# A change to a kernel

A Trainium2 kernel in raw Bass. Each change is traced through the code before it is run; then its result is given, and at the end why.

## The inputs

From the reference program:

~~~python
D_MODEL = 1024
BATCH = 1
SEQ = 1024
DEPTH = 2
CTX_LEN = 256
GRID_W = 64
N_MIXERS = 3
ROPE_BASE = 10000.0
EPS = 1e-6
BLOCK = 128
A_HEADS = 16
A_KV_HEADS = 4
A_GROUP = A_HEADS // A_KV_HEADS
A_HEAD_DIM = D_MODEL // A_HEADS
A_WIDTH = A_HEADS * A_HEAD_DIM
A_KV_WIDTH = A_KV_HEADS * A_HEAD_DIM
A_IN = 2 * A_WIDTH + 2 * A_KV_WIDTH
WINDOW = 128
B_HEADS = 16
B_NOPE = 64
B_ROPE = 32
B_V = 64
B_Q_LORA = D_MODEL // 2
B_KV_LORA = D_MODEL // 4
B_WIDTH = B_HEADS * B_V
B_IN = B_Q_LORA + B_KV_LORA + B_ROPE + B_WIDTH
C_INNER = 2 * D_MODEL
C_HEAD_DIM = 64
C_HEADS = C_INNER // C_HEAD_DIM
C_GROUPS = 4
C_HPG = C_HEADS // C_GROUPS
C_STATE = 128
C_CONV_K = 3
C_CHUNK = 128
C_CONV_DIM = C_INNER + 2 * C_GROUPS * C_STATE
C_IN = C_INNER + C_CONV_DIM + 2 * C_HEADS
DT_MIN = 1e-3
DT_MAX = 1e-1
F32 = jnp.float32
PLE_DIM = 256
RET_HEADS = 4
RET_HEAD_DIM = 128
SB_HEADS = 4
SB_HEAD_DIM = 128
RET_WIDTH = RET_HEADS * RET_HEAD_DIM
SB_WIDTH = SB_HEADS * SB_HEAD_DIM
def setup_inputs(seed=0):
    out = dict(first_inputs(seed))
    for name, value in second_inputs(seed + 1).items():
        if name != "x":
            out[name + "_2"] = value
    return out
def setup_inputs(seed=0):
    import zlib
    import numpy as np
    out = dict(_drawn_inputs(seed))
    spreads = {}
    factors = {'ctx': 3.677,
     'ada_b': 6.358,
     'norm_g': 8.0,
     'a_sink': 8.0,
     'b_q_norm': 8.0,
     'b_w_uq': 3.401,
     'b_kv_norm': 8.0,
     'rwkv_w1_2': 21.515,
     'rwkv_w2_2': 8.0,
     'rwkv_a0_2': 4.103,
     'rwkv_a1_2': 3.935,
     'rwkv_a2_2': 3.957,
     'rwkv_lnx_bias_2': 8.0}
    for name, (base, spread) in spreads.items():
        noise = np.random.default_rng([zlib.crc32(name.encode()), seed]).standard_normal(out[name].shape)
        drawn = base * np.exp(spread * noise) if base else spread * noise
        out[name] = __import__('jax').numpy.asarray(drawn.astype(out[name].dtype))
    for name, factor in factors.items():
        out[name] = (out[name] * factor).astype(out[name].dtype)
    return out
~~~

## The kernel

This version passes the check below. Parts that the changes do not touch are left out, as marked.

~~~python
import math
from contextlib import ExitStack, contextmanager
import numpy as np
import concourse.bass as bass
from concourse import mybir
from concourse.alu_op_type import AluOpType as ALU
F32 = mybir.dt.float32
ACT = mybir.ActivationFunctionType
AX = mybir.AxisListType
P = 128
D = 1024
KD = D // P
CTX_TILES, X_TILES = 2, 8
ALL_TILES = CTX_TILES + X_TILES
BANK = 512
# ... lines 16 to 47 left out
    half = R_DIM // 2
# ... lines 49 to 88 left out
class Steps:
# ... lines 90 to 101 left out
    def end(self):
# ... lines 103 to 108 left out
    def load(self, sp, names=None):
# ... lines 110 to 122 left out
class Ahead:
    def __init__(self, nc, mem, name, core, x, bank, gain, shift, rows, final=None):
# ... lines 125 to 127 left out
        self.stat = mem.enter_context(nc.sbuf_tensor(f"{name}_stat", [P, 2], F32))
# ... lines 129 to 163 left out
class Front:
    def __init__(self, nc, mem, name, core, gain, shift, psum, one_row=False, hT=None):
# ... lines 166 to 168 left out
        self.xn = mem.enter_context(nc.sbuf_tensor(f"{name}_xn", [P, D], F32))
        self.junk = self.xn if one_row else mem.enter_context(nc.sbuf_tensor(f"{name}_squares", [P, D], F32))
        self.hT = mem.enter_context(nc.sbuf_tensor(f"{name}_hT", [P, KD, P], F32)) if hT is None else hT
        self.stat = mem.enter_context(nc.sbuf_tensor(f"{name}_stat", [P, 2], F32))
        self.stat_steps = nc.alloc_semaphore(f"{name}_stat_steps")
        self.xn_made = nc.alloc_semaphore(f"{name}_xn_made")
        self.xT_made = nc.alloc_semaphore(f"{name}_xT_made")
        self.hT_made = nc.alloc_semaphore(f"{name}_hT_made")
# ... lines 177 to 212 left out
class Core:
    def __init__(self, nc, mem):
        self.x = mem.enter_context(nc.sbuf_tensor("x_rows", [P, ALL_TILES, D], F32))
        self.ident = mem.enter_context(nc.sbuf_tensor("ident", [P, P], F32))[:, :]
# ... lines 217 to 222 left out
        self.hT = mem.enter_context(nc.sbuf_tensor("columns", [P, KD, P], F32))[:, :, :]
# ... lines 224 to 237 left out
        last = pe.matmul(bank[thin_rows(k % THIN), 0:n], left[:, :, k], right[:, k, :], start=(k < THIN), stop=(k + THIN >= KD))
# ... lines 239 to 356 left out
class LaterModulation:
    WIDTH = 256
    PER = 256 // P
    CHUNKS = [(0, c) for c in range(8, 12)] + [(1, c) for c in range(12)]
# ... lines 361 to 363 left out
        self.core, self.a, self.rows_out = core, a, rows_out
# ... lines 365 to 369 left out
        self.stored = [sem(f"stored{k}") for k in range(2)]
# ... lines 371 to 442 left out
    uu, tt = halves(u), halves(tmp)
# ... lines 444 to 449 left out
def window_qkv(nc, core, a, qT, kT, v, w_q, q_in, x_in, hT, hT_dram, mask, mask_in, sink_rows, sink_in):
    name = "wq"
    NT, H, KV = ALL_TILES, A_HEADS, A_KV * A_DIM
    with ExitStack() as mem:
# ... lines 454 to 467 left out
        with nc.Block() as block:
# ... lines 469 to 511 left out
            def _(dve):
# ... lines 513 to 518 left out
                def columns(i):
                    dve.wait_ge(xT_made, i)
                    if i >= 2:
                        dve.wait_ge(kv_made, i - 1)
                        dve.wait_ge(hT_stored[i % 2], (i // 2) * 16)
                    h = hT[i % 2]
                    tt(h, xT_banks.rearrange("p (k t) -> p k t", k=KD), fan(core.gain[:, 0, cond(i), :], P), ALU.mult).then_inc(hT_steps, 1)
                    dve.wait_ge(hT_steps, (i - 1) * 2 + 1)
                    tt(h, h, fan(core.shift[:, 0, cond(i), :], P), ALU.add).then_inc(hT_steps, 1)
                split = lambda t, heads: t.rearrange("p h (a s f) -> p h a s f", a=2, s=2)
# ... lines 529 to 787 left out
def gate_and_project(nc, core, name, o, o_from, tiles, weights, late, columns, gate_rows, next_tile, next_gain, next_shift, following, later=None, final=None):
    with ExitStack() as mem:
# ... lines 790 to 795 left out
        gate_in, g_made, silu_made, og_made, ogT_made, ogT_read, y_made, y_steps = (
            nc.alloc_semaphore(f"{name}_{n}") for n in (
# ... lines 798 to 812 left out
        Y_STEPS = 2
        CHUNKS = 0 if later is None else len(later.CHUNKS)
# ... lines 815 to 1058 left out
def latent_gate_and_project(nc, core, o, w_gate, w_gate_in, t1, first_in, w_later, hT, hT_dram, w_out, gate_row, final, following):
    name = "lg"
    PAIRS = X_TILES // 2
    J = 2 * PAIRS
    with ExitStack() as mem:
# ... lines 1064 to 1070 left out
        (b22_in, pair1_in, pair2_in, pair3_in, gate_in, wo_in, scaled, t1_made, t2_made, t3_made, t4_made, silu12_made, silu22_made, silu21_made,
         og11_made, og12_made, og22_made, og21_made, ogT_made, ogT_read, x11_made, x12_made, x22_made, x21_made) = (
            nc.alloc_semaphore(f"{name}_{n}") for n in (
# ... lines 1074 to 1298 left out
def latent_projections(nc, core, a, q_dram, qr_dram, k_dram, kr_dram, v_dram, hT, hT_dram, w_cq, w_cq_in, pair0, pair0_in):
# ... lines 1300 to 1329 left out
    with ExitStack() as mem:
# ... lines 1331 to 1351 left out
        with nc.Block() as block:
            @block.sync
            def _(sp):
# ... lines 1355 to 1378 left out
                X = slice(CTX_TILES * P, ALL_TILES * P)
# ... lines 1380 to 1507 left out
            def _(dve):
# ... lines 1509 to 1514 left out
                def columns(i):
                    cond = 1 if is_ctx(i) else 0
                    dve.wait_ge(xT_made, i)
                    if i >= 2:
                        dve.wait_ge(c_made, i - 1)
                        dve.wait_ge(hT_stored[i % 2], (i // 2) * 16)
                    h = hT[i % 2]
                    tt(h, xT_banks.rearrange("p (k t) -> p k t", k=KD), fan(core.gain[:, 1, cond, :], P), ALU.mult).then_inc(hT_steps, 1)
                    dve.wait_ge(hT_steps, (i - 1) * 2 + 1)
                    tt(h, h, fan(core.shift[:, 1, cond, :], P), ALU.add).then_inc(hT_steps, 1)
# ... lines 1525 to 1670 left out
def latent_attention(nc, core, q_dram, qr_dram, k_dram, kr_dram, v_dram, o, pair0, prefetch):
# ... lines 1672 to 1677 left out
    CHUNKS = [slice(c, min(c + BANK, K)) for c in range(0, K, BANK)]
# ... lines 1679 to 1681 left out
    with ExitStack() as mem:
# ... lines 1683 to 1691 left out
        kr_in, s_made, top_made, neg_made, p_made, pT_made, o_made, oT_moved, back_made, inverse_made, back_read = (
            nc.alloc_semaphore(f"{name}_{n}") for n in (
# ... lines 1694 to 2072 left out
def stick_projections(nc, core, a, weights, hT_dram, o, qT, kT, v):
    name = "sp"
    H, W = R_HEADS, R_HEADS * R_DIM
    LAST, CHUNK = X_TILES - 1, X_TILES // 2
    order = [LAST] + list(range(LAST))
    with ExitStack() as mem:
        hT = mem.enter_context(nc.sbuf_tensor(f"{name}_hT", [P, KD, CHUNK * P], F32))
        w_v, w_g, w_q, w_k = (weights.at[f"w{n}"] for n in range(4))
        hT_in = [nc.alloc_semaphore(f"{name}_hT_in{t}") for t in range(CHUNK)]
        zv_made, zg_made, v_moved, g_moved, turned_made, turned_moved = (
            nc.alloc_semaphore(f"{name}_{n}") for n in ("zv_made", "zg_made", "v_moved", "g_moved", "turned_made", "turned_moved"))
        v_banks, g_banks, turned_banks = [core.banks(n) for n in range(2)], [core.banks(2 + n) for n in range(2)], [core.banks(4 + n) for n in range(4)]
        turns = [(c, h, which) for c in range(2) for h in range(H) for which in range(2)]
        columns = lambda t: slice(t % CHUNK * P, (t % CHUNK + 1) * P)
# ... lines 2087 to 2148 left out
def stick_breaking(nc, core, a, o, qT, kT, v, room, prefetch):
    name = "sk"
    H, N = R_HEADS, X_TILES * P
    SCALE = R_DIM ** -0.5
    CHUNK, ROWS = BANK // P, 3
# ... lines 2154 to 2157 left out
    with ExitStack() as mem:
# ... lines 2159 to 2162 left out
        (mask_in, z_made, soft_steps, relu_made, summed, arg_made, w_made, turned, moved, pv_done, o_read) = (
            nc.alloc_semaphore(f"{name}_{n}") for n in (
# ... lines 2165 to 2277 left out
def project_and_gate(nc, core, a, name, layer, o_row, weights, other, places, t4, p_rows, pT_all, rows=None, heads_in=None, last=None, final=None, following=None):
    PD = 2
    PB = 2 * BANK // (PD * P)
    PAIRS = X_TILES // 2
    J = 2 * PAIRS
    with ExitStack() as mem:
# ... lines 2284 to 2291 left out
        (p_in, o_first_in, o_rest_in, turned, turned_read, t1_made, t2_made, t3_made, t4_made, p_turned, p_moved, pp_made, pp_read,
         sig_made, out_made, x11_made, x12_made, x22_made, x21_made) = (
            nc.alloc_semaphore(f"{name}_{n}") for n in (
# ... lines 2295 to 2306 left out
        if final is not None:
            gain, stat = final[2], sb("stat", [P, 2])
            squares = final[3]
            gain_in, stat_steps, normed, stored = (nc.alloc_semaphore(f"{name}_{n}") for n in ("gain_in", "stat_steps", "normed", "stored"))
        with nc.Block() as block:
# ... lines 2312 to 2434 left out
            def _(dve):
                def t_1(j):
                    b11, _, _, b12 = weights_of(j)
                    dve.tensor_tensor(b12, b12, b11, ALU.subtract).then_inc(t1_made, 1)
                def t_2(j):
                    _, _, b22, t1 = weights_of(j)
# ... lines 2441 to 2527 left out
            def _(pe):
                def turn(j, n):
# ... lines 2530 to 2540 left out
                    src = x(i) if q >= 0 else o_row(i)
                    for k in range(KD):
                        end = pe.transpose(turn_banks(j, n)[:, k * P:(k + 1) * P], src[:, k * P:(k + 1) * P], core.ident)
                    end.then_inc(turned, 1)
                def turn_p(n):
# ... lines 2546 to 2551 left out
                    for t in range(PB):
                        for k in range(PD):
                            at = (t * PD + k) * P
                            end = pe.transpose(p_banks[:, at:at + P], p_rows[:, n * PB + t, k * P:(k + 1) * P], core.ident)
                    end.then_inc(p_turned, 1)
                def gate(m):
# ... lines 2558 to 2564 left out
                    for k in range(PD):
                        end = pe.matmul(pp_bank(m), pT_all[:, i, k * P:(k + 1) * P], wp[:, k, half * BANK:(half + 1) * BANK], start=k == 0, stop=k == PD - 1)
# ... lines 2567 to 2578 left out
                for j in range(J):
                    _, _, b22, t1 = weights_of(j)
# ... lines 2581 to 2583 left out
                    seven.pe_5(pe, j, t1)
# ... lines 2585 to 2607 left out
                        gate(4 * q + 3)
                    if j + 1 < J:
                        seven.pe_2(pe, j + 1, pair_set(j + 1)[0], weights_of(j + 1)[1])
# ... lines 2611 to 2618 stand in the diff
    KEY_STEPS = 6
    def __init__(self, nc, mem, core, a, raw, room):
        sb = lambda n, shape: mem.enter_context(nc.sbuf_tensor(f"rs_{n}", shape, F32))
        quarter = lambda n: [room[f"w{n}"][:, 2 * r:2 * r + 2, :].rearrange("p k n -> p (k n)") for r in range(4)]
        self.core, self.a, self.raw = core, a, raw
        self.r, self.kk, self.sw, self.e1 = quarter(2)
        self.e2, self.e00, self.k0, self.b0 = quarter(3)
        self.v0, self.t1, self.k_k, self.k_a = quarter(0)
# ... lines 2627 to 2629 left out
        self.norm, self.bonus = sb("norm", [P, W_HEADS]), sb("bonus", [P, 2, W_HEADS])
        self.q = {n: nc.alloc_semaphore(f"rs_{n}") for n in self.SIGNALS}
        self.kb_in, self.v_in = ([nc.alloc_semaphore(f"rs_{n}{s}") for s in range(2)] for n in ("kb_in", "v_in"))
    def split(self, t):
        return t.rearrange("p (h d) -> p h d", h=W_HEADS)
    def borrow(self, rows):
        self.first_t1, self.first_k_k, self.first_k_a, self.first_r_k = rows
        self.sum_banks = [self.core.banks(4 + c) for c in range(2)]
    def sp_constants(self, sp):
        sp.dma_start(self.decay_upto[:, :], self.a["decay_upto"]).then_inc(self.q["upto_in"], 16)
    def sp_rows(self, sp):
        first = slice(0, P)
        sp.dma_start(self.k0, self.raw[1][first, :]).then_inc(self.kb_in[0], 16)
        sp.dma_start(self.b0, self.raw[5][first, :]).then_inc(self.kb_in[0], 16)
        sp.dma_start(self.sw, self.raw[4][first, :]).then_inc(self.q["sw_in"], 16)
        sp.dma_start(self.r, self.raw[0][first, :]).then_inc(self.q["r_in"], 16)
    def sp_gains(self, sp, places):
        a = self.a
        for dst, src in zip(places, (a["rwkv_k_k_2"][0], a["rwkv_k_a_2"][0], a["rwkv_r_k_2"][0].rearrange("h d -> (h d)"))):
# ... lines 2649 to 2660 left out
        act.activation(self.first_t1, self.b0, ACT.Identity, bias=self.minus_one[:, :]).then_inc(q["less_one"], 1)
# ... lines 2662 to 2665 left out
        act.activation(self.e2, self.core.banks(4, 2), ACT.Exp, scale=-1.0).then_inc(q["L_moved"], 1)
# ... lines 2667 to 2669 left out
    def act_norms(self, act):
        q = self.q
        act.wait_ge(q["ss_steps"], 2)
        act.activation(self.norm[:, :], self.norm[:, :], ACT.Ln).then_inc(q["ln_made"], 1)
        act.wait_ge(q["ln_made"], 1)
        act.activation(self.norm[:, :], self.norm[:, :], ACT.Exp, scale=-0.5).then_inc(q["rnorm_made"], 1)
        act.wait_ge(q["sw_in"], 16)
        act.activation(self.e00, self.sw, ACT.Exp, scale=math.exp(-0.5)).then_inc(q["own_decay"], 1)
    def dve_keys(self, dve):
        q, tt, k, kk, t1 = self.q, dve.tensor_tensor, self.k0, self.kk, self.first_t1
        dve.wait_ge(q["keys_in"], 3 * 16)
        dve.wait_ge(self.kb_in[0], 32)
        tt(kk, k, self.first_k_k, ALU.mult).then_inc(q["kk_made"], 1)
        dve.wait_ge(q["less_one"], 1)
        tt(t1, t1, self.first_k_a, ALU.mult).then_inc(q["key_steps"], 1)
        dve.wait_ge(q["key_steps"], 1)
        tt(t1, t1, k, ALU.mult).then_inc(q["key_steps"], 1)
        dve.wait_ge(q["kk_made"], 1)
        dve.wait_ge(q["key_steps"], 2)
        tt(k, k, t1, ALU.add).then_inc(q["key_steps"], 1)
    def dve_sums(self, dve):
        q = self.q
        dve.wait_ge(q["kk_squared"], 1)
        dve.tensor_reduce(self.norm[:, :], self.split(self.e00), AX.X, ALU.add).then_inc(q["ss_steps"], 1)
        dve.wait_ge(q["ss_steps"], 1)
        dve.tensor_scalar(self.norm[:, :], self.norm[:, :], 1e-24, None, ALU.max).then_inc(q["ss_steps"], 1)
    def dve_scaled(self, dve):
        q, tt, b, kk = self.q, dve.tensor_tensor, self.b0, self.kk
        dve.wait_ge(q["rnorm_made"], 1)
# ... lines 2699 to 2724 stand in the diff
    R, K, V, G, W, A = range(6)
    STREAMS = (K, R, V, G)
    J = len(STREAMS) * PAIRS
    LOW_TILES = {0: (0, 1, 2), 1: (3, 4, 5), 2: (6, 7)}
    with ExitStack() as mem:
        sb = lambda n, shape: mem.enter_context(nc.sbuf_tensor(f"{name}_{n}", shape, F32))
        hT, mixed, squares = sb("hT", [P, KD, 1 + NT * P]), sb("mixed", [P, 2, KD, 2 * P]), sb("squares", [P, D])
        t2, t3, t4 = (sb(f"t{n}", [P, HK, BANK])[:, :, :] for n in (2, 3, 4))
        norm_columns, mu, stat = sb("norm_columns", [P, KD]), sb("mu", [P, 6, KD]), sb("stat", [P, 2])
# ... lines 2734 to 2742 left out
        s11, s12, s22, s21 = (quads[:, n, :] for n in range(4))
        flat = hT[:, :, :].rearrange("p k t -> p (k t)")
        scan.borrow([flat[:, n * D:(n + 1) * D] for n in range(4)])
# ... lines 2746 to 2755 stand in the diff
        pair_set = lambda j: [mixed[:, j % 2, :, n * P:(n + 1) * P] for n in range(2)]
        letter = {K: "k", R: "r", V: "v", G: "g"}
        stream = lambda j: STREAMS[j // PAIRS]
        halves_of = lambda j: [weights.at[f"{letter[stream(j)]}{n}"] for n in range(2)]
        arrived_of = lambda j: [weights.arrived[f"{letter[stream(j)]}{n}"] for n in range(2)]
# ... lines 2761 to 2767 left out
        with nc.Block() as block:
            @block.sync
            def _(sp):
                sp.dma_start(norm_columns[:, :], columns_of(a["norm_gain_2"][1]), allow_slow_non_contiguous=True).then_inc(small_in, 16)
                for n in range(6):
                    sp.dma_start(mu[:, n, :], columns_of(a["odd_mu_2"][0, n]), allow_slow_non_contiguous=True).then_inc(mu_in, 16)
                for m, (down, up, bias) in enumerate((("rwkv_w1_2", "rwkv_w2_2", "rwkv_w0_2"), ("rwkv_a1_2", "rwkv_a2_2", "rwkv_a0_2"))):
                    sp.dma_start(w_down[:, m, :, :], weight_blocks(a[down][0])).then_inc(lora_in, 16)
                    sp.dma_start(w_up[0:LO, m, :], a[up][0]).then_inc(lora_in, 16)
                    sp.dma_start(w_up[LO:LO + 1, m, :], a[bias][0].unsqueeze(0)).then_inc(lora_in, 16)
                scan.sp_constants(sp)
# ... lines 2779 to 2785 stand in the diff
                for j in range(J):
                    gated = stream(j) == G
                    q = j % PAIRS + 1
                    lows = [(i, m) for i in LOW_TILES.get(j, ()) for m in range(2)]
                    store(j, seven.c11_read, j + 1, s11, 0, 0, stored11)
                    for i, m in lows[0:2]:
                        store_low(i, m)
                    store(j, *((silu12_made, q) if gated else (seven.c12_read, j + 1)), s12, 0, 1, stored12)
                    for i, m in lows[2:3]:
                        store_low(i, m)
                    if j % PAIRS == PAIRS - 1 and j + PAIRS + 1 < J:
                        sp.wait_ge(seven.made7, j + 1)
                        weights.load(sp, [f"{letter[stream(j + PAIRS + 1)]}{n}" for n in range(2)])
                    if j == J - PAIRS - 1:
                        sp.wait_ge(seven.made7, j + 1)
                        sp.wait_ge(stored11, (PAIRS + 1) * 16)
                        sp.wait_ge(stored12, (PAIRS + 1) * 16)
                        scan.sp_rows(sp)
                    store(j, *((silu22_made, q) if gated else (seven.c22_read, j + 1)), s22, 1, 1, stored22)
                    for i, m in lows[3:5]:
                        store_low(i, m)
                    store(j, *((silu21_made, q) if gated else (seven.c21_read, j + 1)), s21, 1, 0, stored21)
# ... lines 2808 to 2811 left out
                            sp.wait_ge(low_stored[m], NT * 16)
                        weights.load(sp, ("r0", "r1"))
                    if j == J - 3:
# ... lines 2815 to 2821 stand in the diff
                for arrived in arrived_of(0):
                    pool.wait_ge(arrived, 16)
                pool.tensor_tensor(t1, t1, b11, ALU.subtract).then_inc(t1_made, 1)
                pool.wait_ge(t1_made, 1)
                pool.tensor_tensor(t2, b22, t1, ALU.subtract).then_inc(t2_made, 1)
                for j in range(J):
                    pa, pb = pair_set(j)
                    pool.wait_ge(mix_made, j + 1)
                    seven.pool_s1(pool, j, pb)
# ... lines 2831 to 2836 stand in the diff
                    act.activation(squares[:, :], x(i), ACT.Square, accum_out=stat[:, 0:1]).then_inc(stat_steps, 1)
                    act.wait_ge(stat_steps, i * 3 + 1)
                    if i:
                        act.wait_ge(xn_made, i)
# ... lines 2841 to 2854 left out
                def c11(j):
                    act.wait_ge(seven.made2, j + 1)
                    if j:
                        act.wait_ge(stored11, j * 16)
                    act.activation(s11, seven.x[j % 2], ACT.Silu if stream(j) == G else ACT.Copy).then_inc(seven.c11_read, 1)
# ... lines 2860 to 2867 left out
                for j in range(J):
# ... lines 2869 to 2895 left out
                    if j == J - 2:
                        scan.act_less_one(act)
                        scan.act_decays(act)
# ... lines 2899 to 2905 left out
            def _(dve):
# ... lines 2907 to 2912 left out
                def columns(i):
                    dve.wait_ge(xT_made, FRONT_PARTS(i + 1))
                    tt(h_at(i), first_banks(i).rearrange("p (k t) -> p k t", k=KD), fan(norm_columns[:, :], P), ALU.mult).then_inc(hT_made, 1)
                def half_columns(i, half):
                    ks = slice(half * HK, (half + 1) * HK)
                    dve.wait_ge(xT_made, FRONT_PARTS(i) + half + 1)
                    tt(h_at(i)[:, ks, :], front_bank.rearrange("p (k t) -> p k t", k=HK), fan(norm_columns[:, ks], P), ALU.mult).then_inc(hT_made, 1)
                def mix(j):
                    i = 2 * (j % PAIRS)
                    out = mixed[:, j % 2, :, :]
                    dve.wait_ge(hT_made, FRONT_PARTS(i + 2))
# ... lines 2924 to 2933 stand in the diff
                        dve.wait_ge(low_made, 2 * i)
                    tt(diff, h_at(i, 1, 1), h_at(i), ALU.subtract).then_inc(diff_made, 1)
                    dve.wait_ge(diff_made, i + 1)
                    for m, n in enumerate((W, A)):
                        if i:
                            dve.wait_ge(down_made, 2 * i)
                        tt(low_of(m), diff, fan(mu[:, n, :], P), ALU.mult).then_inc(low_steps, 1)
                        dve.wait_ge(low_steps, 2 * i + m + 1)
                        tt(low_of(m), low_of(m), h_at(i), ALU.add).then_inc(low_made, 1)
                def t_1(j):
                    for arrived in arrived_of(j):
                        dve.wait_ge(arrived, 16)
                    b11, _, _, b12 = weights_of(j)
                    tt(b12, b12, b11, ALU.subtract).then_inc(t1_made, 1)
                def t_2(j):
                    _, _, b22, t1 = weights_of(j)
                    dve.wait_ge(t1_made, j // PAIRS + 1)
                    dve.wait_ge(seven.made6, j)
                    tt(t2, b22, t1, ALU.subtract).then_inc(t2_made, 1)
                def t_3(j):
# ... lines 2954 to 2956 left out
                    tt(t3, t2, weights_of(j)[0], ALU.subtract).then_inc(t3_made, 1)
                def t_4(j):
                    if j:
                        dve.wait_ge(seven.made4, j)
                    tt(t4, weights_of(j)[1], t2, ALU.subtract).then_inc(t4_made, 1)
                def c12(j):
                    if j:
                        dve.wait_ge(stored12, j * 16)
                    seven.dve_c12(dve, j, s12)
                def c22(j):
                    if j:
                        dve.wait_ge(stored22, j * 16)
                    seven.dve_c22(dve, j, s22)
                def c21(j):
                    if j:
                        dve.wait_ge(stored21, j * 16)
                    seven.dve_c21(dve, j, s21)
                dve.memset(scan.minus_one[:, :], -1.0).then_inc(scan.q["ones_made"], 1)
                dve.memset(hT[:, :, 0:1], 0.0).then_inc(zeroed, 1)
                dve.memset(hidden[LO:LO + 1, :, :], 1.0).then_inc(ones_made, 1)
                scale(0)
# ... lines 2978 to 2987 stand in the diff
                low_mix(0)
                for j in range(J):
                    lows = LOW_TILES.get(j, ())
                    next_low = LOW_TILES.get(j + 1, (None,))[0]
                    fronts = [i for i in (EARLY + 2 * j, EARLY + 2 * j + 1) if i < NT]
                    turning, last = j % PAIRS == PAIRS - 1 and j + 1 < J, j == J - 1
# ... lines 2994 to 2996 left out
                    if j == 0:
                        t_3(0)
                        mix(1)
                    if last:
                        scan.dve_sums(dve)
# ... lines 3002 to 3006 left out
                    if j == 0:
                        t_4(0)
                    if fronts:
# ... lines 3010 to 3023 stand in the diff
                    if fronts:
                        half_columns(fronts[1], 0)
                    if len(lows) > 2:
                        low_mix(lows[2])
                    if fronts:
                        half_columns(fronts[1], 1)
# ... lines 3030 to 3037 stand in the diff
                        mix(j + 2)
                    if j == J - 2:
                        scan.dve_keys(dve)
            @block.tensor
            def _(pe):
                def turn(bank, ks):
                    for k in ks:
                        at = (k - ks[0]) * P
                        end = pe.transpose(bank[:, at:at + P], xn[:, k * P:(k + 1) * P], core.ident)
                    end.then_inc(xT_made, 1)
                def first_turn(i):
                    pe.wait_ge(xn_made, i + 1)
                    if i >= 2:
                        pe.wait_ge(hT_made, i - 1)
                    turn(first_banks(i), range(KD))
                def half_turn(i, half):
                    pe.wait_ge(xn_made, i + 1)
                    pe.wait_ge(hT_made, FRONT_PARTS(i) + half)
                    turn(front_bank, range(half * HK, (half + 1) * HK))
                def down(i):
# ... lines 3058 to 3060 left out
                    else:
                        pe.wait_ge(hT_made, EARLY)
                        pe.wait_ge(lora_in, 6 * 16)
                        pe.wait_ge(ones_made, 1)
                    for m in range(2):
                        for k in range(KD):
                            end = pe.matmul(down_bank[0:LO, m * P:(m + 1) * P], w_down[:, m, k, :], low_of(m)[:, k, :], start=(k == 0), stop=(k == KD - 1))
                        end.then_inc(down_made, 1)
                def up(i, m):
                    pe.wait_ge(hidden_made, 2 * i + m + 1)
                    if 2 * i + m:
                        pe.wait_ge(low_moved, 2 * i + m)
                    for c in range(0, D, BANK):
# ... lines 3074 to 3080 stand in the diff
                    seven.pe_1(pe, j, pair_set(j)[0], weights_of(j)[0])
                for i in range(2):
                    first_turn(i)
                begin(0)
# ... lines 3085 to 3087 left out
                for j in range(J):
                    lows = LOW_TILES.get(j, ())
                    fronts = [i for i in (EARLY + 2 * j, EARLY + 2 * j + 1) if i < NT]
                    _, _, b22, t1 = weights_of(j)
# ... lines 3092 to 3094 left out
                    seven.pe_5(pe, j, t1)
# ... lines 3096 to 3137 left out
class LastOutput:
    def __init__(self, nc, mem, core):
        H, N = W_HEADS, W_DIM
# ... lines 3141 to 3146 left out
        self.summed, self.mean_made, self.dev_made, self.dev_squared, self.var_made, self.ln_made, self.rstd_made, self.y_steps, self.y_done = (
            nc.alloc_semaphore(f"last_{n}") for n in ("summed", "mean_made", "dev_made", "dev_squared", "var_made", "ln_made", "rstd_made", "y_steps", "y_done"))
# ... lines 3149 to 3179 left out
def rwkv_scan(nc, core, a, raw, y_dram, scan, last_output, load_weights, heads_in):
    name = "rs"
    NT, H, N, PAIRS, CHUNKS = X_TILES, W_HEADS, W_DIM, W_HEADS // 2, P // W_CHUNK
# ... lines 3183 to 3186 left out
    with ExitStack() as mem:
        sb = lambda n, shape: mem.enter_context(nc.sbuf_tensor(f"{name}_{n}", shape, F32))
        row = lambda n: sb(n, [P, D])
        r, kk, sw, e1, e2, t1 = scan.r, scan.kk, scan.sw, scan.e1, scan.e2, scan.t1
        squares, dev, lnx_g, mean, var, ln_eps = (last_output.squares, last_output.dev, last_output.lnx_g, last_output.mean, last_output.var, last_output.ln_eps)
        k, b, v, e0 = [scan.k0, scan.k1], [scan.b0, row("b1")[:, :]], [scan.v0, scan.v1], [scan.e00, row("e01")[:, :]]
# ... lines 3193 to 3202 left out
        eC, bonus, norm = sb("eC", [P, 2, PAIRS, CHUNKS]), scan.bonus, scan.norm
# ... lines 3204 to 3210 left out
        KEY_STEPS, FIRST_STEPS, Y_STEPS = 6, 8, 3
# ... lines 3212 to 3219 left out
            eng.tensor_tensor(kk, k[s], k_k, ALU.mult).then_inc(q["kk_made"], 1)
            eng.wait_ge(q["less_one"], i + 1)
            eng.tensor_tensor(t1, t1, k_a, ALU.mult).then_inc(q["key_steps"], 1)
            eng.wait_ge(q["key_steps"], i * KEY_STEPS + 1)
            eng.tensor_tensor(t1, t1, k[s], ALU.mult).then_inc(q["key_steps"], 1)
            eng.wait_ge(q["kk_made"], i + 1)
            eng.wait_ge(q["key_steps"], i * KEY_STEPS + 2)
            eng.tensor_tensor(k[s], k[s], t1, ALU.add).then_inc(q["key_steps"], 1)
        def bonus_rows(eng, i):
            eng.wait_ge(q["r_in"], 16 * (i + 1))
            eng.wait_ge(q["key_steps"], i * KEY_STEPS + 3)
            eng.tensor_tensor(t1, r, r_k, ALU.mult).then_inc(q["key_steps"], 1)
            eng.wait_ge(q["key_steps"], i * KEY_STEPS + 4)
            eng.tensor_tensor(t1, t1, k[i % 2], ALU.mult).then_inc(q["bonus_rows"], 1)
        def scale_rows(eng, i):
            s = i % 2
            eng.wait_ge(q["rnorm_made"], i + 1)
            eng.tensor_tensor(heads(kk), heads(kk), fan(norm[:, :], N), ALU.mult).then_inc(q["key_steps"], 1)
            eng.wait_ge(q["key_steps"], i * KEY_STEPS + 5)
            eng.tensor_tensor(b[s], kk, b[s], ALU.mult).then_inc(q["key_steps"], 1)
            eng.wait_ge(q["own_decay"], i + 1)
            eng.wait_ge(q["L_moved"], (i + 1) * 2)
            eng.tensor_tensor(e0[s], e1, e0[s], ALU.mult).then_inc(q["before_made"], 1)
            eng.wait_ge(q["before_made"], i + 1)
            eng.tensor_tensor(e0[s], kk, e0[s], ALU.mult).then_inc(q["x_ready"], 1)
            eng.wait_ge(q["key_steps"], (i + 1) * KEY_STEPS)
            eng.tensor_tensor(b[s], b[s], e2, ALU.mult).then_inc(q["x_ready"], 1)
            eng.tensor_tensor(e1, r, e1, ALU.mult).then_inc(q["x_ready"], 1)
            eng.wait_ge(q["bonus_rows"], i + 1)
            eng.tensor_tensor(k[s], k[s], e2, ALU.mult).then_inc(q["x_ready"], 1)
        with nc.Block() as block:
            @block.sync
            def _(sp):
                at = lambda i: slice(i * P, (i + 1) * P)
                def load_keys(i):
                    sp.dma_start(k[i % 2], raw[1][at(i), :]).then_inc(kb_in[i % 2], 16)
                    sp.dma_start(b[i % 2], raw[5][at(i), :]).then_inc(kb_in[i % 2], 16)
                def load_values(i):
                    sp.dma_start(v[i % 2], raw[2][at(i), :]).then_inc(v_in[i % 2], 16)
                def load_decays(i):
                    sp.dma_start(sw, raw[4][at(i), :]).then_inc(q["sw_in"], 16)
                def load_queries(i):
                    sp.dma_start(r, raw[0][at(i), :]).then_inc(q["r_in"], 16)
                def load_gates(i):
                    sp.dma_start(g, raw[3][at(i), :]).then_inc(q["g_in"], 16)
                param = lambda n: a[n][0].partition_broadcast(P)
                scan.sp_gains(sp, (k_k, k_a, r_k))
                for dst, src in ((decay_of[:, :], a["decay_of"]), (masks[:, :, 0, :], a["chunk_masks"]),
                                 (masks[:, :, 1, :], a["chunk_masks"]), (first_level[:, :, :], a["first_level"]), (chunk_ident[:, :], a["chunk_ident"]),
# ... lines 3269 to 3274 stand in the diff
                for i in range(NT):
                    if i + 1 < NT:
                        sp.wait_ge(q["LC_made"], i + 1)
                        sp.wait_ge(q["own_decay"], i + 1)
# ... lines 3279 to 3282 left out
                        sp.wait_ge(q["x_ready"], i * 4 + 3)
                        load_queries(i + 1)
                    else:
                        sp.wait_ge(q["LC_made"], NT)
                        sp.wait_ge(q["t_made"], NT * ITEMS)
                        sp.wait_ge(q["bonus_made"], NT)
                        sp.wait_ge(q["s_prod"], (NT - 1) * CHUNKS)
                        load_weights(sp)
                    if i:
                        if i + 1 < NT:
                            sp.wait_ge(q["y_prod"], i)
                            sp.wait_ge(q["y_started"], 2 * i - 1)
                            load_values(i + 1)
                        sp.wait_ge(q["y_done"], i)
                        sp.dma_start(y_dram[at(i - 1), :], y).then_inc(q["stored"], 16)
# ... lines 3298 to 3300 left out
                sp.wait_ge(q["stored"], (NT - 1) * 16)
                sp.dma_start(scan.heads, y_dram.rearrange("(t p) d -> p t d", p=P)[:, 0:2, :]).then_inc(heads_in, 16)
                sp.wait_ge(q["g_in"], NT * 16)
            @block.gpsimd
            def _(pool):
                tt = pool.tensor_tensor
                pool.wait_ge(q["keys_in"], KEY_CONSTS * 16)
                pool.wait_ge(q["params_in"], CONSTS * 16)
                def start_output(i):
                    pool.wait_ge(v_in[i % 2], 16 * (i // 2 + 1))
# ... lines 3311 to 3316 stand in the diff
                def finish_output(i):
                    pool.wait_ge(q["rstd_made"], i + 1)
                    tt(heads(dev[:, :]), heads(dev[:, :]), fan(var[:, :], N), ALU.mult).then_inc(q["y_steps"], 1)
# ... lines 3320 to 3322 left out
                    pool.wait_ge(q["y_started"], 2 * i + 2)
                    tt(y, y, dev[:, :], ALU.add).then_inc(q["y_steps"], 1)
                    pool.wait_ge(q["y_steps"], i * Y_STEPS + 3)
                    pool.wait_ge(q["g_in"], 16 * (i + 1))
                    tt(y, y, g, ALU.mult).then_inc(q["y_done"], 1)
                for i in range(NT):
                    if i + 1 < NT:
                        keys(pool, i + 1)
                    if i:
                        pool.wait_ge(q["first_steps"], (i + 1) * FIRST_STEPS)
                        start_output(i - 1)
                    if i + 1 < NT:
                        bonus_rows(pool, i + 1)
# ... lines 3336 to 3340 left out
            def _(act):
# ... lines 3342 to 3354 left out
                def less_one(i):
# ... lines 3356 to 3427 left out
                    dve.tensor_reduce(norm[:, :], heads(e0[i % 2]), AX.X, ALU.add).then_inc(q["ss_steps"], 1)
                    dve.wait_ge(q["ss_steps"], i * 2 + 1)
                    dve.tensor_scalar(norm[:, :], norm[:, :], 1e-24, None, ALU.max).then_inc(q["ss_steps"], 1)
                def bonus_sums(i):
                    dve.wait_ge(q["bonus_rows"], i + 1)
                    dve.tensor_reduce(bonus[:, i % 2, :], heads(t1), AX.X, ALU.add).then_inc(q["bonus_made"], 1)
# ... lines 3434 to 3454 left out
                    steps = Steps(dve, q["first_steps"], FIRST_STEPS // 2, 0, i * FIRST_STEPS + half * (FIRST_STEPS // 2))
# ... lines 3456 to 3514 left out
            def _(pe):
                at = lambda h: slice((h % 2) * N, (h % 2 + 1) * N)
                head = lambda h: slice(h * N, (h + 1) * N)
                split = lambda h: slice((h % 2) * BANK + (h // 2) * N, (h % 2) * BANK + (h // 2 + 1) * N)
# ... lines 3519 to 3525 left out
                def turn_rows(i, n):
                    src = (e0[i % 2], b[i % 2], e1, k[i % 2])[n // 2]
# ... lines 3528 to 3684 left out
def program(nc, a, out):
    with ExitStack() as mem:
# ... lines 3687 to 3693 left out
        room = rooms.enter_context(nc.sbuf_tensor("first_weights", [P, KD, BANK], F32))
        both = ExitStack()
        mem.enter_context(both)
        hT = [core.hT, both.enter_context(nc.sbuf_tensor("other_columns", [P, KD, P], F32))[:, :, :]]
        cq_in = nc.alloc_semaphore("latent_w_cq_in")
        with ExitStack() as layer:
            o = layer.enter_context(nc.sbuf_tensor("window_o", [P, ALL_TILES, D], F32))
            window_hT = nc.dram_tensor("window_hT_rows", [ALL_TILES - 2, P, KD, P], F32, kind="Internal").ap()
            gate_tiles = [ALL_TILES - 2, ALL_TILES - 1] + list(range(ALL_TILES - 2))
            columns = Columns(nc, "window_columns", hT, [None, None] + [window_hT[t] for t in range(ALL_TILES - 2)])
# ... lines 3704 to 3761 left out
        even.at.update({f"w{n}": rooms.enter_context(nc.sbuf_tensor(f"room{n}", [P, KD, width], F32)) for n in range(1, 4)})
        weights, room = even, even.at
        with ExitStack() as layer:
# ... lines 3765 to 3784 left out
            with ExitStack() as held:
                weights.at["wp"] = held.enter_context(nc.sbuf_tensor("output0_wp", [P, 2, D], F32))
# ... lines 3787 to 3789 left out
        raw = nc.dram_tensor("rwkv_raw", [6, X_TILES * P, D], F32, kind="Internal").ap()
        y = nc.dram_tensor("rwkv_y", [X_TILES * P, D], F32, kind="Internal").ap()
        scan = FirstRows(nc, rooms, core, a, raw, room)
        with stage(nc):
            rwkv_projections(nc, core, a, raw, first, room, scan)
        with ExitStack() as layer:
# ... lines 3796 to 3802 left out
            weights.at["wg1"] = layer.enter_context(nc.sbuf_tensor("output1_wg1", [P, KD, BANK], F32))
# ... lines 3804 to 3829 left out
~~~

## The check

Each version is built for the chip and then run in the instruction-level simulator with its race detector on. The run must end, and the outputs must be finite and agree with the reference within bounds. A version can fail by a data race, a semaphore race, a deadlock, NaN or inf, wrong values, a read of memory that it has not written, or a refusal by the build. The simulator fills memory that was never written with NaN and refuses most reads of bytes that still belong to an earlier tile.

## Change 1, to the kernel above

~~~diff
--- before.py
+++ after.py
@@ -2611,8 +2611,8 @@
                     if 0 <= q + 1 < PAIRS:
                         gate(4 * (q + 1))
 class FirstRows:
-    SIGNALS = ("upto_in", "keys_in", "params_in", "ones_made", "r_in", "sw_in", "g_in", "stored", "L_made", "L_moved", "before_made", "own_decay", "kk_made", "less_one",
-               "key_steps", "kk_squared", "ss_steps", "ln_made", "rnorm_made", "bonus_rows", "bonus_made", "x_ready", "y_started", "t_made", "t_moved",
+    SIGNALS = ("upto_in", "rows_out", "keys_in", "params_in", "ones_made", "r_in", "sw_in", "g_in", "stored", "L_made", "L_moved", "before_made", "own_decay", "kk_made", "less_one",
+               "key_steps", "kk_squared", "ss_steps", "ln_made", "rnorm_made", "bonus_step", "bonus_rows", "bonus_made", "x_ready", "y_started", "t_made", "t_moved",
                "LC_made", "eC_made", "a_made", "a_masked", "l_made", "g_prod", "g_moved", "first_steps", "z_made", "z_moved", "join_made",
                "joined", "hm_made", "hm_moved", "tg_made", "tg_moved", "u_made", "u_moved", "y_state", "s_prod", "s_summed", "s_moved",
                "y_prod", "summed", "mean_made", "dev_made", "dev_squared", "var_made", "act_steps", "rstd_made", "y_steps", "y_done")
@@ -2699,26 +2699,32 @@
         dve.wait_ge(q["key_steps"], 3)
         tt(self.split(kk), self.split(kk), fan(self.norm[:, :], W_DIM), ALU.mult).then_inc(q["key_steps"], 1)
         dve.wait_ge(q["key_steps"], 4)
-        tt(b, kk, b, ALU.mult).then_inc(q["key_steps"], 1)
+        tt(b, kk, b, ALU.mult).then_inc(q["key_steps"], 2)
+    def dve_before(self, dve):
+        q = self.q
+        dve.wait_ge(q["own_decay"], 1)
+        dve.wait_ge(q["L_moved"], 2)
+        dve.tensor_tensor(self.e00, self.e1, self.e00, ALU.mult).then_inc(q["before_made"], 1)
     def dve_decayed(self, dve):
         q, tt, b, kk, e0, e1 = self.q, dve.tensor_tensor, self.b0, self.kk, self.e00, self.e1
-        dve.wait_ge(q["own_decay"], 1)
-        dve.wait_ge(q["L_moved"], 2)
-        tt(e0, e1, e0, ALU.mult).then_inc(q["before_made"], 1)
         dve.wait_ge(q["before_made"], 1)
         tt(e0, kk, e0, ALU.mult).then_inc(q["x_ready"], 1)
-        dve.wait_ge(q["key_steps"], 5)
+        dve.wait_ge(q["key_steps"], self.KEY_STEPS)
         tt(b, b, self.e2, ALU.mult).then_inc(q["x_ready"], 1)
         dve.wait_ge(q["r_in"], 16)
         tt(e1, self.r, e1, ALU.mult).then_inc(q["x_ready"], 1)
+    def pool_bonus(self, pool):
+        q, t1 = self.q, self.first_t1
+        pool.wait_ge(q["r_in"], 16)
+        pool.wait_ge(q["key_steps"], 3)
+        pool.tensor_tensor(t1, self.r, self.first_r_k, ALU.mult).then_inc(q["bonus_step"], 1)
+        pool.wait_ge(q["bonus_step"], 1)
+        pool.tensor_tensor(t1, t1, self.k0, ALU.mult).then_inc(q["bonus_rows"], 1)
     def dve_bonus(self, dve):
-        q, tt, k, t1 = self.q, dve.tensor_tensor, self.k0, self.first_t1
-        tt(t1, self.r, self.first_r_k, ALU.mult).then_inc(q["key_steps"], 1)
-        dve.wait_ge(q["key_steps"], self.KEY_STEPS)
-        tt(t1, t1, k, ALU.mult).then_inc(q["bonus_rows"], 1)
+        q, k = self.q, self.k0
         dve.wait_ge(q["bonus_rows"], 1)
-        tt(k, k, self.e2, ALU.mult).then_inc(q["x_ready"], 1)
-        dve.tensor_reduce(self.bonus[:, 0, :], self.split(t1), AX.X, ALU.add).then_inc(q["bonus_made"], 1)
+        dve.tensor_tensor(k, k, self.e2, ALU.mult).then_inc(q["x_ready"], 1)
+        dve.tensor_reduce(self.bonus[:, 0, :], self.split(self.first_t1), AX.X, ALU.add).then_inc(q["bonus_made"], 1)
 def rwkv_projections(nc, core, a, raw, weights, room, scan):
     name = "rp"
     LO, PAIRS, NT = LORA, X_TILES // 2, X_TILES
@@ -2746,10 +2752,10 @@
         seven = Seven(nc, mem, f"{name}_seven", [core.banks(n) for n in range(4)])
         (small_in, mu_in, lora_in, zeroed, ones_made, stat_steps, xn_made, xT_made, hT_made, mix_steps, mix_made, diff_made, low_steps, low_made, down_made,
          hidden_made, up_made, low_moved, t1_made, t2_made, t3_made, t4_made, silu12_made, silu22_made, silu21_made,
-         stored11, stored12, stored22, stored21) = (nc.alloc_semaphore(f"{name}_{n}") for n in (
+         stored11, stored12, stored22, stored21, first_steps, first_mixed) = (nc.alloc_semaphore(f"{name}_{n}") for n in (
              "small_in", "mu_in", "lora_in", "zeroed", "ones_made", "stat_steps", "xn_made", "xT_made", "hT_made", "mix_steps", "mix_made", "diff_made", "low_steps",
              "low_made", "down_made", "hidden_made", "up_made", "low_moved", "t1_made", "t2_made", "t3_made", "t4_made", "silu12_made", "silu22_made", "silu21_made",
-             "stored11", "stored12", "stored22", "stored21"))
+             "stored11", "stored12", "stored22", "stored21", "first_steps", "first_mixed"))
         low_stored = [nc.alloc_semaphore(f"{name}_low_stored{m}") for m in range(2)]
         x = lambda i: core.x[:, i + CTX_TILES, :]
         h_at = lambda i, n=1, back=0: hT[:, :, 1 + i * P - back:1 + (i + n) * P - back]
@@ -2779,7 +2785,7 @@
                 def store(j, made, count, src, n, half, stored):
                     i = 2 * (j % PAIRS) + n
                     sp.wait_ge(made, count)
-                    sp.dma_start(raw[stream(j)][i * P:(i + 1) * P, half * BANK:(half + 1) * BANK], src).then_inc(stored, 16)
+                    sp.dma_start(raw[stream(j)][i * P:(i + 1) * P, half * BANK:(half + 1) * BANK], src).then_inc(scan.q["rows_out"] if j == J - 1 else stored, 16)
                 def store_low(i, m):
                     sp.wait_ge(low_moved, 2 * i + m + 1)
                     sp.dma_start(raw[(W, A)[m]][i * P:(i + 1) * P, :], low_rows[:, m, :]).then_inc(low_stored[m], 16)
@@ -2815,7 +2821,7 @@
                         sp.wait_ge(mix_made, J)
                         scan.sp_gains(sp, (scan.first_k_k, scan.first_k_a, scan.first_r_k))
                 for stored in (stored11, stored12, stored22, stored21):
-                    sp.wait_ge(stored, J * 16)
+                    sp.wait_ge(stored, (J - 1) * 16)
             @block.gpsimd
             def _(pool):
                 b11, _, b22, t1 = weights_of(0)
@@ -2831,6 +2837,7 @@
                     seven.pool_s2(pool, j, pa)
                     seven.pool_s4(pool, j, pa)
                     seven.pool_s3(pool, j, pa, pb)
+                scan.pool_bonus(pool)
             @block.scalar
             def _(act):
                 def norm(i):
@@ -2924,10 +2931,18 @@
                     if j >= 2:
                         dve.wait_ge(seven.made4, j - 1)
                     tt(out, h_at(i, 2, 1), h_at(i, 2), ALU.subtract).then_inc(mix_steps, 1)
-                    dve.wait_ge(mix_steps, j + 1)
+                    dve.wait_ge(mix_steps, j)
                     for k in range(KD):
                         end = dve.scalar_tensor_tensor(out[:, k, :], out[:, k, :], mu[:, stream(j), k:k + 1], h_at(i, 2)[:, k, :], ALU.mult, ALU.add)
                     end.then_inc(mix_made, 1)
+                def mix_first(i):
+                    out = mixed[:, 0, :, i * P:(i + 1) * P]
+                    dve.wait_ge(hT_made, i + 1)
+                    tt(out, h_at(i, 1, 1), h_at(i), ALU.subtract).then_inc(first_steps, 1)
+                    dve.wait_ge(first_steps, i + 1)
+                    for k in range(KD):
+                        end = dve.scalar_tensor_tensor(out[:, k, :], out[:, k, :], mu[:, stream(0), k:k + 1], h_at(i)[:, k, :], ALU.mult, ALU.add)
+                    end.then_inc(first_mixed if i == 0 else mix_made, 1)
                 def low_mix(i):
                     dve.wait_ge(hT_made, FRONT_PARTS(i + 1))
                     if i:
@@ -2978,10 +2993,11 @@
                 dve.wait_ge(small_in, 16)
                 columns(0)
                 scale(1)
-                columns(1)
                 dve.wait_ge(zeroed, 1)
                 dve.wait_ge(mu_in, 6 * 16)
-                mix(0)
+                mix_first(0)
+                columns(1)
+                mix_first(1)
                 for i in range(2, EARLY):
                     scale(i)
                     columns(i)
@@ -3010,14 +3026,15 @@
                         half_columns(fronts[0], 1)
                     if last:
                         scan.dve_scaled(dve)
+                    if turning:
+                        t_1(j + 1)
                     c12(j)
                     if fronts:
                         scale(fronts[1])
                     if turning:
-                        t_1(j + 1)
                         t_2(j + 1)
                     if last:
-                        scan.dve_decayed(dve)
+                        scan.dve_before(dve)
                     c22(j)
                     if turning:
                         t_3(j + 1)
@@ -3030,8 +3047,10 @@
                     if next_low is not None:
                         low_mix(next_low)
                     if last:
+                        scan.dve_decayed(dve)
+                    c21(j)
+                    if last:
                         scan.dve_bonus(dve)
-                    c21(j)
                     if turning:
                         t_4(j + 1)
                     if j + 2 < J:
@@ -3074,7 +3093,10 @@
                         end = pe.matmul(up_banks[:, c:c + BANK], hidden[:, m, :], w_up[:, m, c:c + BANK], start=True, stop=True)
                     end.then_inc(up_made, 1)
                 def begin(j):
-                    pe.wait_ge(mix_made, j + 1)
+                    if j:
+                        pe.wait_ge(mix_made, j + 1)
+                    else:
+                        pe.wait_ge(first_mixed, 1)
                     if j % PAIRS == 0:
                         for arrived in arrived_of(j):
                             pe.wait_ge(arrived, 16)
@@ -3269,6 +3291,7 @@
                                  (levels[:, :, :], a["levels"]), (lnx_g[:, :], param("rwkv_lnx_gain_2")), (lnx_b, param("rwkv_lnx_bias_2"))):
                     sp.dma_start(dst, src).then_inc(q["params_in"], 16)
                 load_values(0)
+                sp.wait_ge(q["rows_out"], 64)
                 load_gates(0)
                 load_keys(1)
                 load_values(1)
@@ -3311,6 +3334,8 @@
                     pool.wait_ge(q["bonus_made"], i + 1)
                     if i:
                         pool.wait_ge(q["stored"], i * 16)
+                    else:
+                        pool.wait_ge(q["rows_out"], 64)
                     tt(heads(y), heads(v[i % 2]), fan(bonus[:, i % 2, :], N), ALU.mult).then_inc(q["y_started"], 1)
                     pool.wait_ge(q["y_started"], 2 * i + 1)
                     tt(y, y, lnx_b, ALU.add).then_inc(q["y_started"], 1)
~~~

### Trace

1. Hunks in order.
- `SIGNALS` gains `rows_out` and `bonus_step`.
- `dve_scaled` ends with an increment of 2. `dve_before` is split from `dve_decayed`. `pool_bonus` takes over the two products on `first_t1`, and `dve_bonus` keeps the `k` scaling and the reduce.
- Semaphores `first_steps` and `first_mixed` are added.
- The last trip's stores increment `rows_out`, and the closing waits drop to `(J - 1) * 16`.
- `pool_bonus` runs after the pool loop.
- `mix` waits `mix_steps` at `j`. `mix_first(i)` fills `mixed[:, 0, :, i*P:(i+1)*P]`.
- The DVE start becomes `mix_first(0)`, `columns(1)`, `mix_first(1)`.
- `t_1(j + 1)` moves before `c12(j)`. In the last trip `dve_before` takes the old place of `dve_decayed`, `dve_decayed` goes before `c21`, and `dve_bonus` after it.
- `begin(0)` waits `first_mixed`.
- In the scan, SP and Pool wait `rows_out` at 64.

2. Counts of the mixing. J = 4 streams × 4 pairs = 16. `mix_made` gets 1 from `mix_first(1)` and 15 from `mix(1)` to `mix(15)`, so 16. That meets `sp.wait_ge(mix_made, J)` and Pool's `j + 1`. `mix_steps` is 1 after the subtract of `mix(1)`, where the wait is 1; at j = 7 it is 7, at j = 15 it is 15. `first_steps` gives 1 and 2 against waits of 1 and 2. All agree.

3. Does `mix_first` read columns not yet written? `mix_first(0)` reads columns 0..127 (shifted) and 1..128. Column 0 comes from the memset behind `zeroed`, which is awaited, and the rest from `columns(0)` behind `hT_made` 1. `mu_in` is awaited at 96. `mix_first(1)` reads columns 128..256 after `hT_made` reaches 2. The in-place read of `out` waits on `first_steps`, which the Trainium skill's VectorE page asks for in a same-engine read after write.

4. Can TensorE take half a pair too early? `begin(0)` hands `pair_set(0)[0]`, columns 0:P of the slot, to `pe_1`. The last of the eight `scalar_tensor_tensor` instructions of `mix_first(0)` raises `first_mixed`, and VectorE is strict FIFO. The second half first meets `pool_s1(pool, 0, pb)` after `mix_made` 1. `pe_5` takes only `t1` in its printed arguments; the inside of `Seven` is left out, and its other right-tile product presumably follows the S products. No printed line uses `pb` on TensorE earlier.

5. Does the earlier `pe_1(0)` hit a bank that `columns(1)` still reads? `Seven` owns `core.banks(n)` for n 0 to 3. The definition of `first_banks` is left out. Later `fronts` pairs need NT − EARLY even, and `range(2, EARLY)` implies further first turns. Nothing printed shows an overlap with banks 0–3.

6. `t_1(j + 1)` ahead of `c12(j)`: can DVE stall for weights whose load SP issues only after `c12(j)`? At j = 3 it wants r0/r1. Their load sits behind `low_stored[m]` at `NT * 16`, and the last low tiles are in trip 2 (`2: (6, 7)`); the exact condition of the load is left out. If it is issued at the end of SP's trip 2, it needs `c21_read` 3 and those low stores, and neither waits for `c12(3)`, so there is no cycle. At j = 7 V is wanted; SP loaded it in trip 3. At j = 11 G is wanted, loaded in trip 7 after `made7` 8. `t_1` writes the next stream's `b12`, which products of the present stream do not read.

7. `key_steps`. `dve_keys` gives 1, 2, 3; `dve_scaled` gives 4, then 6. `dve_decayed` waits 6, and it reads `b` after that product. In the scan, `i * KEY_STEPS + 1` for i = 1 is 7, which is right with a base of 6. Is an increment of 2 on a compute instruction legal? The Trainium skill's overview says compute semaphores increment by 1. No printed check of the builder refuses 2, and no wait looks for 5. This stays a modest risk of refusal.

8. `pool_bonus`. Its `first_r_k` comes from the gains; DVE waited `keys_in` at 48 before `key_steps` rose, so waiting 3 covers it. `self.r` is covered by `r_in` 16. Writing `t1` comes after its last DVE reader, the add that makes `key_steps` 3. The second product waits `bonus_step`, and reads `k0` finished at step 3. DVE rescales `k` and reduces `first_t1` only after `bonus_rows` 1. Both products have SBUF operands only, so Pool may run them.

9. Can the last trip hang? Pool needs `key_steps` 3 from trip J−2 and `r_in` from SP's trip 11; neither needs `c21(15)`. DVE issues `c21(15)` before waiting `bonus_rows`. `dve_before` waits `own_decay` and `L_moved` where the old code did. No cycle forms.

10. Order on `e0`, `e1`: `dve_before` writes `e00` from `e1` and raises `before_made`; `dve_decayed` waits it before multiplying `e00` again and before rewriting `e1`. The `x_ready` order stays e0, b, e1, k, which matches the tuple in `turn_rows`.

11. Stores. `stored11` gets trips 0 to 14, 240; trip 15 waits `15 * 16` = 240, and the closing wait is 240. `rows_out` gets four times 16 = 64, and both waits ask for the full total, so no partial sum is used. `load_gates(0)` and later gate loads come after SP's wait, so `raw[3]` of tiles 6 and 7 is landed.

12. What of the source bytes `s11`..`s21` after the projections' stack closes? The four DMAs may still read `quads` while the scan starts. SP waits 64 before `load_gates(0)`, `load_keys(1)`, `load_values(1)`; Pool waits it before its first write of `y` in `start_output(0)`. SP's constants and `load_values(0)` are issued before the wait, and ACT and DVE have no printed wait on it. The places of the masks, `lnx_g` and the work buffers are left out, so no collision can be shown. The extra wait for `y` fits a layout in which `y` falls over `quads`.

13. Four more semaphores are allocated; the total cannot be formed from the printed lines.

14. Weighing. Every printed count closes. The riskiest new access is the outstanding read of `quads` across the stage, closed for `y` by `pool.wait_ge(q["rows_out"], 64)` and for the gate loads by SP's wait. A data race on an unseen scan buffer ranks first among what remains, then refusal of the increment of 2. The forecast is that the version will pass.

Verdict before the run: it passes the check (chance of passing: 75 in 100).

### Result

The version passed the check. It also gave the right result on a Trainium2 chip.

## Why change 1 passed

A near version failed with a semaphore race:

~~~text
SemaphoreRace: Pool (I-23206) clears semaphore 242:rp_stored11 from 256 to 0 but is not ordered after these increments of it, which may then land after it:
  SP (I-21076) (incremented it to 256)
~~~

From that version to this one:

~~~diff
--- before.py
+++ after.py
@@ -2612,5 +2612,5 @@
                         gate(4 * (q + 1))
 class FirstRows:
-    SIGNALS = ("upto_in", "keys_in", "params_in", "ones_made", "r_in", "sw_in", "g_in", "stored", "L_made", "L_moved", "before_made", "own_decay", "kk_made", "less_one",
+    SIGNALS = ("upto_in", "rows_out", "keys_in", "params_in", "ones_made", "r_in", "sw_in", "g_in", "stored", "L_made", "L_moved", "before_made", "own_decay", "kk_made", "less_one",
                "key_steps", "kk_squared", "ss_steps", "ln_made", "rnorm_made", "bonus_step", "bonus_rows", "bonus_made", "x_ready", "y_started", "t_made", "t_moved",
                "LC_made", "eC_made", "a_made", "a_masked", "l_made", "g_prod", "g_moved", "first_steps", "z_made", "z_moved", "join_made",
@@ -2758,5 +2758,4 @@
              "stored11", "stored12", "stored22", "stored21", "first_steps", "first_mixed"))
         low_stored = [nc.alloc_semaphore(f"{name}_low_stored{m}") for m in range(2)]
-        scan.rows_stored, scan.all_stored = (stored11, stored12, stored22, stored21), J * 16
         x = lambda i: core.x[:, i + CTX_TILES, :]
         h_at = lambda i, n=1, back=0: hT[:, :, 1 + i * P - back:1 + (i + n) * P - back]
@@ -2787,5 +2786,5 @@
                     i = 2 * (j % PAIRS) + n
                     sp.wait_ge(made, count)
-                    sp.dma_start(raw[stream(j)][i * P:(i + 1) * P, half * BANK:(half + 1) * BANK], src).then_inc(stored, 16)
+                    sp.dma_start(raw[stream(j)][i * P:(i + 1) * P, half * BANK:(half + 1) * BANK], src).then_inc(scan.q["rows_out"] if j == J - 1 else stored, 16)
                 def store_low(i, m):
                     sp.wait_ge(low_moved, 2 * i + m + 1)
@@ -3293,6 +3292,5 @@
                     sp.dma_start(dst, src).then_inc(q["params_in"], 16)
                 load_values(0)
-                for stored in scan.rows_stored:
-                    sp.wait_ge(stored, scan.all_stored)
+                sp.wait_ge(q["rows_out"], 64)
                 load_gates(0)
                 load_keys(1)
@@ -3338,6 +3336,5 @@
                         pool.wait_ge(q["stored"], i * 16)
                     else:
-                        for stored in scan.rows_stored:
-                            pool.wait_ge(stored, scan.all_stored)
+                        pool.wait_ge(q["rows_out"], 64)
                     tt(heads(y), heads(v[i % 2]), fan(bonus[:, i % 2, :], N), ALU.mult).then_inc(q["y_started"], 1)
                     pool.wait_ge(q["y_started"], 2 * i + 1)
~~~

The easiest place to break was the last trip's four stores, which this change leaves in flight when the projection stage ends. In the near version all 16 trips incremented `stored11` and its three siblings to 256. The closing wait, outside the shown diff and so identical, stopped at `(J - 1) * 16` = 240, and the waits for 256 came only in the scan. The message shows Pool clearing `rp_stored11` "from 256 to 0" with the last SP increment unordered before it.

The line that keeps this version right is `.then_inc(scan.q["rows_out"] if j == J - 1 else stored, 16)`. Each stage semaphore now receives 15 × 16 = 240, exactly what the closing wait requires. The four late increments go to `rows_out`, made in `FirstRows`, which the scan still uses. There SP and Pool both wait for the full 4 × 16 = 64, before `load_gates(0)` and before the first `y` write.

The deciding rule comes from the message: a clear must be ordered after every earlier increment of that semaphore, which may otherwise land after it. The code that issues the clear is left out; it likely belongs to the stage's end. Waiting for the full count of a DMA follows the Trainium skill's DMA page.

The trace in hindsight. The forecast was right. Step 11 decided it: it counts 240 and 64 correctly and matches each to its wait. It does not ask when the stage's semaphores are cleared, which is the hazard that the near version met, so the reason for `rows_out` is only half given. Steps 5, 6 and 12 rested on left-out lines: the banks of `first_banks`, the condition of the r0/r1 load, and the addresses of the scan's buffers. Step 4 presumed the order inside `Seven`. The pass settles those doubts for the checker, along with the increment of 2 in step 7 and the semaphore total in step 13. The chip run gave the right result, though it does not prove every timing safe.

To carry over. When a change lets DMAs outlive the stage that issued them, check that their increments go to a semaphore that the stage's end does not clear, and that the closing wait equals the total of the increments left on each one it does clear.
